# A change to a kernel

A Trainium2 kernel in raw Bass. Each change is traced through the code before it is run; then its result is given, and at the end why.

## The inputs

From the reference program:

~~~python
D_MODEL = 1024
BATCH = 1
SEQ = 1024
DEPTH = 1
CTX_LEN = 256
GRID_W = 64
D_MIX = D_MODEL
W_A = D_MIX // 4
W_B = D_MIX // 4
W_C = D_MIX // 4
W_D = D_MIX - W_A - W_B - W_C
MLSTM_HEADS = 4
MLSTM_HD = W_A // MLSTM_HEADS
MLSTM_CHUNK = 64
SGU_GROUPS = 4
SGU_GD = W_B // SGU_GROUPS
SGU_CHUNK = 128
CONV_WIDTH = 31
CONV_PAD = CONV_WIDTH // 2
S5_P = 16
S5_GROUPS = W_D // S5_P
S5_N = 64
D_FF = -(-8 * D_MODEL // (3 * 256)) * 256
ALPHA = (2 * DEPTH) ** 0.25
BETA = (8 * DEPTH) ** -0.25
LN_EPS = 1e-5
OFF_B = 4 * W_A + 4 * MLSTM_HEADS
OFF_C = OFF_B + 2 * W_B
OFF_D = OFF_C + 2 * W_C
P_IN = OFF_D + W_D
_first_inputs = first_inputs
_narrow_inputs = first_inputs
EPS = 1e-6
CONV_WIDTH_2 = 4
MIX_WIDTH = 2 * D_MODEL
ATT_HEAD_DIM = 64
ATT_WIDTH = MIX_WIDTH // 4
ATT_HEADS = ATT_WIDTH // ATT_HEAD_DIM
Q_BLOCK = 128
SSD_HEAD_DIM = 64
SSD_WIDTH = MIX_WIDTH // 2
SSD_HEADS = SSD_WIDTH // SSD_HEAD_DIM
SSD_GROUPS = 2
SSD_STATE = 128
SSD_CHUNK = 128
DT_MIN = 0.001
def setup_inputs(seed=0):
    out = dict(first_inputs(seed))
    for name, value in second_inputs(seed + 1).items():
        if name != "x":
            out[name + "_2"] = value
    return out
def setup_inputs(seed=0):
    import zlib
    import numpy as np
    out = dict(_drawn_inputs(seed))
    spreads = {}
    factors = {'s5_glu_b': 8.0,
     'norm_g_2': 6.458,
     'q_norm_g_2': 8.0,
     'k_norm_g_2': 8.0,
     'forget_b_2': 8.0,
     'ssd_conv_b_2': 64.0,
     'ssd_dt_bias_2': 2.919,
     'ssd_d_2': 200.0,
     'ssd_norm_g_2': 47.361,
     'lru_conv_b_2': 8.0,
     'lru_w_a_2': 6.585,
     'lru_b_a_2': 200.0,
     'lru_w_x_2': 3.319,
     'lru_b_x_2': 64.0}
    for name, (base, spread) in spreads.items():
        noise = np.random.default_rng([zlib.crc32(name.encode()), seed]).standard_normal(out[name].shape)
        drawn = base * np.exp(spread * noise) if base else spread * noise
        out[name] = jnp.asarray(drawn.astype(out[name].dtype))
    for name, factor in factors.items():
        out[name] = (out[name] * factor).astype(out[name].dtype)
    return out
~~~

## The kernel

This version passes the check below. Parts that the changes do not touch are left out, as marked.

~~~python
import math
from contextlib import ExitStack, contextmanager
import concourse.bass as bass
from concourse import mybir
P = 128
F32 = mybir.dt.float32
ALU = mybir.AluOpType
ACT = mybir.ActivationFunctionType
AX = mybir.AxisListType.X
PSB = 512
D = 1024
KT = D // P
T = 1024
NT = T // P
HALF = 512
# ... lines 16 to 18 left out
HEADS, HD = 4, 64
# ... lines 20 to 32 left out
ALPHA = 2.0 ** 0.25
LN_EPS = 1e-5
EPS = 1e-6
ATT_W, ATT_H, ATT_HD = 512, 8, 64
SSD_W, SSD_H, SSD_P, SSD_G, SSD_N, SSD_C = 1024, 16, 64, 2, 128, 128
# ... lines 38 to 45 left out
XL_OFF = DT_OFF + SSD_H
ZL_OFF = XL_OFF + LRU_W
# ... lines 48 to 60 left out
    def view(self, at, *shape, parts=P):
        n = math.prod(shape)
        assert at + n <= self.size, (at, shape)
        if at < X0:
            assert at + n <= X0
            v = self.t[0:parts, at:at + n]
        else:
            v = self.work[0:parts, at - X0:at - X0 + n]
        if len(shape) == 2:
            v = v.rearrange("p (a b) -> p a b", b=shape[1])
        elif len(shape) == 3:
            v = v.rearrange("p (a b c) -> p a b c", b=shape[1], c=shape[2])
        return v
# ... lines 74 to 80 left out
COL = {}
# ... lines 82 to 84 left out
        COL[_name] = (_at, _n)
# ... lines 86 to 94 left out
M_WX = M_SC2 + 8
M_SMALL = M_WX + 32
# ... lines 97 to 120 left out
            def _(pool):
                first = free[0]
                for a, b in zip(free, free[1:] + [None]):
                    if b != a + 1:
                        pool.sem_clear(range(first, a + 1))
                        first = b
        used_semaphores[0] = 0
def semaphores(nc, S, ctx, prefix, names):
    n = len(names.split())
    if S.group is None:
        clear_if_used_up(nc, n)
    used_semaphores[0] += n
    return Named({n: ctx.enter_context(nc.semaphore(f"{prefix}_{n}")) for n in names.split()})
# ... lines 134 to 160 left out
def rounded(nc, S, name, at, *shape):
    return nc.alloc_sbuf_tensor_at(name, [P, *shape], FR, offset=S.base + 4 * at)
def psum(nc, ctx, name, *shape):
    return ctx.enter_context(nc.psum_tensor(name, [P, *shape], F32))
def col(S, name, i=0, n=1, parts=slice(0, P)):
    at, _ = COL[name]
# ... lines 167 to 171 left out
        self.nc, self.S, self.chunks, self.ring, self.rows = nc, S, list(range(first, last)), ring, rows
# ... lines 173 to 186 left out
        def turn(n):
            pe.wait_ge(s.rowc, n + 1)
            for j in range(4):
                at = 2 * (4 * n + j)
                t = pe.transpose(self.turns[:, at:at + 2], self.rows[n % 2][:, j * P:(j + 1) * P],
                                 self.S.ident[0:2, 0:2])
            t.then_inc(s.turned, 1)
# ... lines 194 to 212 left out
        at, _ = COL["b_mod"]
# ... lines 214 to 220 left out
        A = S.arena
# ... lines 222 to 253 left out
            def _(act):
                for n in range(md.n):
                    md.load(act, w_mod, n)
                act.wait_ge(s.cols, 3)
                nc.scalar.activation(S.cs[:, :, 0], col(S, "c", 0, 8), ACT.Silu).then_inc(s.silu, 1)
                nc.scalar.activation(S.cs[:, :, 1], col(S, "c_ctx", 0, 8), ACT.Silu).then_inc(s.silu, 1)
                for b, (k, src, n0, n) in enumerate(turns):
                    if src is xtok:
                        act.wait_ge(s.turned, 3 + b + 1)
                        nc.scalar.activation(S.xT[:, k, n0 * P:(n0 + n) * P], ps[:, (3 + b) % B, 0:n * P], ACT.Copy,
                                             scale=ALPHA).then_inc(s.x_out, 1)
            @block.gpsimd
            def _(pool):
                pool.memset(S.ident, 0.0).then_inc(s.memset, 1)
                for m in (S.ones, S.t_le, S.t_ge, S.t_lt, S.t_gt):
                    pool.memset(m, 1.0).then_inc(s.memset, 1)
                pool.memset(S.mean, 1.0 / D).then_inc(s.memset, 1)
                pool.wait_ge(s.memset, 7)
                pool.affine_select(out=S.ident, in_=S.ident, compare_op=ALU.not_equal, fill=1.0, base=0,
                                   pattern=[[-1, P]], channel_multiplier=1).then_inc(s.masks, 1)
                for m, sign, op in ((S.t_le, 1, ALU.is_ge), (S.t_ge, -1, ALU.is_ge),
                                    (S.t_lt, 1, ALU.is_gt), (S.t_gt, -1, ALU.is_gt)):
                    pool.affine_select(out=m, in_=m, compare_op=op, fill=0.0, base=0, pattern=[[sign, P]],
                                       channel_multiplier=-sign).then_inc(s.masks, 1)
# ... lines 278 to 322 left out
class Chain:
    def __init__(self, engine, sem):
        self.engine, self.sem, self.n = engine, sem, 0
    def __call__(self, ins):
        ins.then_inc(self.sem, 1)
        self.n += 1
        self.engine.wait_ge(self.sem, self.n)
# ... lines 330 to 341 left out
    A = S.arena
# ... lines 343 to 362 left out
            def _(sp):
                sp.dma_start(bias, I["mlstm_gate_bias"].broadcast_to([P, 16])).then_inc(s.bias, 16)
# ... lines 365 to 438 left out
            def _(act):
                act.wait_ge(s.act, 1)
                nc.scalar.activation(e, e, ACT.Exp).then_inc(s.exped, 1)
                act.wait_ge(s.exped, 1)
                nc.scalar.activation(ln, e, ACT.Ln, bias=1.0).then_inc(s.exped, 1)
                act.wait_ge(s.act, 2)
                nc.scalar.activation(S.expn, S.expn, ACT.Exp, scale=-1.0).then_inc(s.exped, 1)
                act.wait_ge(s.low, 1)
                nc.scalar.activation(low, low, ACT.Exp).then_inc(s.exped, 1)
# ... lines 448 to 476 left out
def stage_mlstm(nc, I, S):
    A = S.arena
# ... lines 479 to 485 left out
    W = A.view(z, 4, 4 * P)
# ... lines 487 to 670 left out
def stage_mlstm_out(nc, I, S):
    A = S.arena
    h = S.htok
    NH = NT * HEADS
    flat = h.rearrange("p i h d -> p (i h) d")
    sq = A.view(SV0, NH, HD)
# ... lines 677 to 702 left out
            def _(act):
                act.wait_ge(s.root, 1)
                nc.scalar.activation(rs, rs, ACT.Sqrt).then_inc(s.root, 1)
            @block.tensor
            def _(pe):
                pe.wait_ge(s.dve, 7)
                for n in range(4):
                    c, half = n // 2, n % 2
                    for i in range(4):
                        t = pe.transpose(ps[:, n, i * P:(i + 1) * P],
                                         h[:, 4 * half + i, 2 * c:2 * c + 2, :].rearrange("p h d -> p (h d)"),
                                         S.ident)
                    t.then_inc(s.turned, 1)
# ... lines 716 to 729 left out
    A = S.arena
    V = Views()
    DT = 2 * KT
    NS = S5CC + S5C
    V.N_CA = 2 * DT * 9 * S5P
    V.CA0 = X0
    V.ca = [A.view(X0 + i * DT * 9 * S5P, DT, 9 * S5P) for i in range(2)]
    z = KC0 + DT * 9 * S5P
    V.pw = [A.view(z + i * DT * 9, 9, DT) for i in range(2)]
    z += 2 * DT * 9
    V.bb = [A.view(z + i * DT * S5P, DT, S5P) for i in range(2)]
    z += 2 * DT * S5P
    V.p = [A.view(z + i * DT, DT) for i in range(9)] + [A.view(WR0 + 10368 + i * DT, DT) for i in range(15)]
    assert z + 9 * DT <= SV0
    V.wv = [A.view(Z0 + i * 2048, DT, S5L * S5P) for i in range(2)]
    V.T = [A.view(SV0, S5G, P), A.view(X0 + V.N_CA, S5G, P)]
    V.Kb = A.view(U50, S5G, P)
    V.K = A.view(U5C0, S5G, P)
    V.wvT = [A.view(SV0 + i * 2048, DT, P) for i in range(2)]
    V.tab = [A.view(X0 + i * DT * NS, DT, NS) for i in range(2)]
    V.UT = A.view(X0 + 2 * DT * NS, S5G, S5C + 2 * S5CC)
    V.st = [A.view(SV0 + i * DT * NS, DT, NS) for i in range(2)]
    V.ca_back = Z0 + 6 * T
    V.w_back = WR0 + 4 * T
    V.yc = A.view(H0, S5L, W_MIX)
    V.ys = A.view(C0, 2, T)
    return V
def stage_front(nc, I, S):
    V = s5_views(S)
    A = S.arena
# ... lines 760 to 770 left out
    for i in range(NT):
        tok = slice(i * P, (i + 1) * P)
        jobs.append((lambda k, tok=tok: S.hT[:, k, tok], lambda k: wt[:, k, 272:528], P, 256, "sv", i))
    for i in range(NT):
        tok = slice(i * P, (i + 1) * P)
        jobs.append((lambda k, tok=tok: S.hT[:, k, tok], lambda k: wt[:, k, 0:272], P, 272, "vg", i))
    for i in range(NTC):
        tok = slice(i * P, (i + 1) * P)
        jobs.append((lambda k, tok=tok: S.ctxT[:, k, tok], lambda k: wt[:, k, 0:272], P, 272, "vg", NT + i))
# ... lines 780 to 783 left out
    for i in range(NTC):
        tok = slice(i * P, (i + 1) * P)
        jobs.append((lambda k, tok=tok: S.ctxT[:, k, tok], lambda k: wk[:, k, :], P, W_MIX, "kc", i))
# ... lines 787 to 789 left out
    at = SV0
# ... lines 791 to 802 left out
    G, GD = 4, 64
# ... lines 804 to 808 left out
    st, mv, var = A.view(z, NT, 6), A.view(z + 48, NT, 2), A.view(z + 64, NT)
# ... lines 810 to 812 left out
    with memory(S) as ctx:
# ... lines 814 to 820 left out
        pa = psum(nc, ctx, "fr_a", 2, PSB)
# ... lines 822 to 824 left out
        with block_of(nc, S) as block:
# ... lines 826 to 862 left out
            def _(pe):
# ... lines 864 to 873 left out
                def job(n):
                    sta, mov, rows, cols, kind, _ = jobs[n]
# ... lines 876 to 982 left out
            def _(pool):
                pool.memset(V.K, 0.0).then_inc(p.zeros, 1)
                pool.memset(V.Kb, 0.0).then_inc(p.zeros, 1)
# ... lines 986 to 1249 left out
def stage_s5(nc, I, S):
    V = s5_views(S)
    A = S.arena
# ... lines 1253 to 1266 left out
    with memory(S) as ctx:
# ... lines 1268 to 1271 left out
        po = psum(nc, ctx, "s6_o", 2, PSB)
# ... lines 1273 to 1276 left out
            def _(sp):
                sp.dma_start(A.view(V.w_back, 6 * T), S.spill[:, V.N_CA:]).then_inc(s.back, 16)
                def load(n):
                    if n >= 2:
                        sp.wait_ge(m.done, n - 1)
                    a = (MOD_H + n // 2) * HALF
                    sp.dma_start(ring[n % 2], w_mod[:, HK * (n % 2):HK * (n % 2) + HK, a:a + HALF])\
                        .then_inc((m.w0, m.w1)[n % 2], 16)
                load(0)
                load(1)
                sp.dma_start(A.view(V.ca_back, V.N_CA), S.spill[:, 0:V.N_CA]).then_inc(s.back, 16)
                for n in range(2, DT):
                    load(n)
# ... lines 1290 to 1352 left out
            def _(act):
                for b in range(4):
                    act.wait_ge(s.out, b + 1)
                    g0 = 8 * (b // 2) + b % 2
                    nc.scalar.activation(
                        V.yc.rearrange("c j (g p) -> c g j p", g=S5G)[:, g0:g0 + 7:2, :, :],
                        po[:, b % 2, :].rearrange("c (g j p) -> c g j p", g=4, j=S5L),
                        ACT.Gelu_apprx_tanh).then_inc(s.gelu, 1)
# ... lines 1361 to 1418 left out
    V = s5_views(S)
    A = S.arena
# ... lines 1421 to 1427 left out
            def _(sp):
                sp.dma_start(gw, I["s5_glu_w"].rearrange("l (k p) n -> p (l k) n", p=P)).then_inc(s.w, 16)
            @block.tensor
            def _(pe):
                pe.wait_ge(s.w, 16)
                for n in range(4):
                    m, h = n // 2, n % 2
                    for k in range(2):
                        mm = pe.matmul(ps[:, n, :], gw[:, k, m * P:(m + 1) * P], V.ys[:, k, h * HALF:(h + 1) * HALF],
                                       start=(k == 0), stop=(k == 1))
                    mm.then_inc(s.done, 1)
            @block.scalar
            def _(act):
                for n in range(4):
                    m, h = n // 2, n % 2
                    act.wait_ge(s.done, n + 1)
                    nc.scalar.activation(sig[:, m, h * HALF:(h + 1) * HALF], ps[:, n, :], ACT.Sigmoid,
                                         bias=col(S, "s5_glu_b", m)).then_inc(s.sig, 1)
            @block.vector
            def _(dve):
                for m in range(2):
                    dve.wait_ge(s.sig, 2 * m + 2)
                    nc.vector.tensor_tensor(S.yT[:, 6 + m, :], V.ys[:, m, :], sig[:, m, :], ALU.mult)
XC0 = C0
ZS0 = XC0 + 12 * T
XT0 = ZS0 + NT * SSD_W
BT0 = XT0 + NT * SSD_W
YY0 = BT0 + NT * SSD_G * SSD_N
SM0 = XC0 + 22 * T + 6 * KT * P * 11 // 8 + 4 * HALF + 400
# ... lines 1457 to 1463 left out
def stage_back(nc, I, S):
    here = lambda name, at, *shape: nc.alloc_sbuf_tensor_at(name, [P, *shape], F32, offset=S.base + 4 * at)
    h_part = S.first_half
    at = X0 + TILE8
# ... lines 1468 to 1487 left out
    kept = S.kept[1].rearrange("p (k t) -> p k t", t=T)
# ... lines 1489 to 1508 left out
    with ExitStack() as ctx:
        s = semaphores(nc, S, ctx, "bk", "x0 x1 raw0 raw1 hi lo used y_hi y_lo out h_hi t h_lo x silu mult hid_hi hid_lo"
                                         " acc sums centered squared var root sqrt rs scaled final sent0 sent1 scaled2 hh rest")
        raw, xs, sent = (s.raw0, s.raw1), (s.x0, s.x1), (s.sent0, s.sent1)
        pi = psum(nc, ctx, "bk_in", 4, PSB)
        others = psum(nc, ctx, "bk_out", 4, PSB)
        po, pn = others[:, 0:2, :], others[:, 2:4, :]
        next_part = SsdProjection(nc, I, S, ctx, pi, others, [w_raw[:, i].rearrange("p k c -> p (k c)") for i in range(2)],
                                  s.lo, s.used, s.hid_lo, sent)
        with nc.Block() as block:
            @block.sync
            def _(sp):
                for n in range(LAST):
                    if n >= 2:
                        sp.wait_ge(s.lo, n - 1)
                    kt, src = piece(n)
                    sp.dma_start(w_raw[:, n % 2, 0:kt, :], src).then_inc(raw[n % 2], 16)
                next_part.sync(sp)
# ... lines 1527 to 1619 left out
            def _(act):
# ... lines 1621 to 1650 left out
                def root(g):
                    act.wait_ge(s.root, g + 1)
                    nc.scalar.activation(rs, rs, ACT.Sqrt).then_inc(s.sqrt, 1)
                def h_hi(half, k):
                    act.wait_ge(s.scaled, KT * half + k + 1)
                    nc.scalar.activation(h_part[:, 0, k, :], r[:, k, cut[half]], ACT.Identity, bias=S.h_b[:, k:k + 1],
                                         scale=S.h_w[:, k:k + 1]).then_inc(s.h_hi, 1)
                def x(half, k):
                    act.wait_ge(s.h_lo, KT * half + k + 1)
                    nc.scalar.activation(r[:, k, cut[half]], r[:, k, cut[half]], ACT.Identity, bias=S.x_b[:, k:k + 1],
                                         scale=S.x_w[:, k:k + 1]).then_inc(s.x, 1)
# ... lines 1662 to 1674 left out
                def into_block_2(half, k):
                    act.wait_ge(s.scaled2, KT * half + k + 1)
                    nc.scalar.activation(S.h2(0, k, half * HALF, HALF), r[:, k, cut[half]], ACT.Copy,
                                         scale=col(S, "norm_g_2", k)).then_inc(s.hh, 1)
# ... lines 1679 to 1744 left out
            def _(dve):
# ... lines 1746 to 1781 left out
                def root(g, bank=1, eps=LN_EPS):
# ... lines 1783 to 1788 left out
                def scale(half, ks):
# ... lines 1790 to 1818 left out
                def out(half, m):
                    dve.wait_ge(s.x, KT * half + m + 1)
                    dve.wait_ge(s.used, first_of(half) + IN + 2 * m + 2)
                    nc.vector.scalar_tensor_tensor(out=r[:, m, cut[half]], in0=po[:, m % 2, :],
                                                   scalar=S.mod[:, m + 40, 0:1], in1=r[:, m, cut[half]],
                                                   op0=ALU.mult, op1=ALU.add).then_inc(s.out, 1)
# ... lines 1825 to 1953 left out
    A = S.arena
    V = Views()
    V.dtok, V.dt, V.adt, V.et, V.e, V.ln, V.ww = (A.view(SM0 + 128 * i, NT, SSD_H) for i in range(7))
    V.dtb, V.alog, V.dsk = (A.view(SM0 + 896 + 16 * i, SSD_H) for i in range(3))
    V.ea, V.ds = (A.view(M_SMALL + 128 * i, NT, SSD_H) for i in range(2))
# ... lines 1959 to 1962 left out
        self.nc, self.I, self.S, self.ps, self.pt, self.raw = nc, I, S, ps, pt, raw
        self.raw_taken, self.slot_taken, self.small_free, self.stored = raw_taken, slot_taken, small_free, stored
        A = S.arena
        self.w = I["w_in_2"].rearrange("l (k p) n -> p (l k) n", p=P)
        self.V = ssd_small(S)
        self.xc = A.view(XC0, 12, T)
        self.pads = [A.view(ZS0 + j * (T + 4), T + 4) for j in range(4)]
        self.zs = A.view(ZS0, NT, SSD_W)
        self.xt = A.view(XT0, NT, SSD_W)
# ... lines 1972 to 2008 left out
        s, w, V = self.s, self.w, self.V
# ... lines 2010 to 2030 left out
        s, S, u = self.s, self.S, self.unit(n, h)
# ... lines 2032 to 2043 left out
        s, S, ps, pt = self.s, self.S, self.ps, self.pt
# ... lines 2045 to 2091 left out
        nc, s, V = self.nc, self.s, self.V
# ... lines 2093 to 2138 left out
        nc, S, s, V = self.nc, self.S, self.s, self.V
        taps = lambda m, k: col(S, "ssd_conv_w_2", 12 * k + m)
        step = Chain(dve, s.dve)
# ... lines 2142 to 2176 left out
def stage_lru(nc, I, S):
    A = S.arena
    w = I["w_in_2"].rearrange("l (k p) n -> p (l k) n", p=P)
    xc, r, g, m2 = (A.view(Z0 + i * 4 * T, 4, T) for i in range(4))
    W = Pieces(nc, S, "lj", Z0 + 16 * T, 4, T)
    bd = A.view(W.end, 8, P)
    e, ln, ww, cl = (A.view(W.end + T + i * 4, 4) for i in range(4))
# ... lines 2184 to 2186 left out
    off = [XL_OFF + m * P for m in range(4)] + [ZL_OFF + m * P for m in range(4)]
    keep = S.kept_mix[1].rearrange("p (m t) -> p m t", t=T)
    with memory(S) as ctx:
# ... lines 2190 to 2192 left out
        pg = psum(nc, ctx, "lr_ps", 4, PSB)
# ... lines 2194 to 2341 left out
def stage_project_att(nc, I, S):
    A = S.arena
# ... lines 2344 to 2346 left out
    W = Pieces(nc, S, "aj", VB0 + 6 * T, 4, 4 * FW)
# ... lines 2348 to 2351 left out
    sq = A.view(W.end + 2 * T, T)
    fw = [A.view(W.end + 3 * T + i * 64, NT, ATT_H) for i in range(4)]
    f, e, ln, ww = fw
# ... lines 2355 to 2364 left out
    with memory(S) as ctx:
# ... lines 2366 to 2370 left out
        with block_of(nc, S) as block:
# ... lines 2372 to 2389 left out
            def _(pe):
                def mean(m):
                    pe.wait_ge(s.squared, m + 1)
                    if m:
                        pe.wait_ge(s.eps, m)
                    for h in range(2):
                        mm = pe.matmul(pm[:, h, :], S.blk, sq[:, h * HALF:(h + 1) * HALF], start=True, stop=True)
                    mm.then_inc(s.mean, 1)
# ... lines 2398 to 2430 left out
            def _(act):
# ... lines 2432 to 2436 left out
                def root(m):
# ... lines 2438 to 2517 left out
def stage_attention(nc, I, S):
    A = S.arena
    NP, G = ATT_H // 2, 4
# ... lines 2521 to 2523 left out
    mix = A.view(MA0, 4, T)
# ... lines 2525 to 2531 left out
    inv = A.view(ML0 + 2 * T, 2, HALF)
    MR = rounded(nc, S, "at_MR", ML0 + 3 * T, 2, HALF)
    at = C0 + T
    ones_r = rounded(nc, S, "at_ones", at, P)
    ident_r = rounded(nc, S, "at_ident", at + 128, P)
    late_r = rounded(nc, S, "at_late", at + 256, P)
    early_r = rounded(nc, S, "at_early", at + 384, P)
# ... lines 2539 to 2575 left out
    with memory(S) as ctx:
        s = semaphores(nc, S, ctx, "at", "set ct ctc q_d q_a consts scores logits m hi x turned mr soft exped pv num sums to"
                                         " fro0 fro1 rec away bcast zaed inv out back")
# ... lines 2579 to 2581 left out
        po = psum(nc, ctx, "at_o", 2, PSB)
# ... lines 2583 to 2592 left out
        with block_of(nc, S) as block:
            @block.sync
            def _(sp):
                sp.dma_start(A.view(H0, TILE8), S.kept_mix[0]).then_inc(s.back, 16)
                for n in range(H - 1):
                    sp.wait_ge(s.sums, 2 * n + 2)
                    for e in range(2):
                        sp.dma_start(S.sums[0][n, e:e + 1, :], sm[64 - 64 * e:65 - 64 * e, n % 2, :]).then_inc(s.to, 16)
                    sp.wait_ge(s.to, 32 * n + 32)
                    if n >= 2:
                        sp.wait_ge(s.away, 16 * n - 16)
                    sp.dma_start(r16[:, n % 2, :], S.sums[0][n].rearrange("e (q s) -> (e q) s", s=64))\
                        .then_inc(fro[n % 2], 16)
                sp.wait_ge(s.back, 16)
# ... lines 2607 to 2679 left out
            def _(act):
# ... lines 2681 to 2692 left out
                for n, kind, u in order:
                    if kind == "turn":
# ... lines 2695 to 2697 left out
                        nc.scalar.activation(MR[:, n % 2, :], pr[:, banks[(n, "turn")] % 3, :], ACT.Copy).then_inc(s.mr, 1)
                    elif kind == "soft":
# ... lines 2700 to 2704 left out
                        for e in range(2):
                            act.wait_ge(s.soft, 2 * k + e + 1)
                            nc.scalar.activation(PT[:, 2 * (k % 3) + e, a:HALF], pw[:, (2 * k + e) % 3, a:HALF],
                                                 ACT.Exp, bias=ct[:, j, 2 * p + e:2 * p + e + 1]).then_inc(s.exped, 1)
                        if j == 0 and n:
                            numerators(n - 1)
                        if j == 1 and g == 1 and p < NP - 2:
                            nc.scalar.activation(qk_r[p + 2][:, :], qk[:, p + 2, :], ACT.Copy).then_inc(s.q_a, 1)
                        if j == 3 and g == 1 and p < NP - 2:
                            nc.scalar.activation(qk_r[6 + p][:, :], qk[:, 6 + p, :], ACT.Copy).then_inc(s.q_a, 1)
                numerators(H - 1)
                for e in range(2):
                    nc.scalar.activation(inv[part[e], (H - 1) % 2, :], po[part[1 - e], e, :], ACT.Copy).then_inc(s.num, 1)
            @block.gpsimd
            def _(pool):
                pool.memset(ones_r[:, :].bitcast(F32), 1.0).then_inc(s.set, 1)
                for n, (p, g) in enumerate(halves):
# ... lines 2722 to 2724 left out
                    if n < H - 1:
# ... lines 2726 to 2736 left out
                        pool.tensor_tensor(mix[:, p, cut], num[:, n % 2, :], inv[:, n % 2, :], ALU.mult).then_inc(s.out, 1)
            @block.vector
            def _(dve):
                step = Chain(dve, s.hi)
# ... lines 2741 to 2744 left out
                nc.vector.tensor_copy(ident_r[:, :], S.ident)
                nc.vector.tensor_scalar(late_r[:, :], S.t_ge, -1.0, 1e30, ALU.add, ALU.mult)
                nc.vector.tensor_scalar(early_r[:, :], S.t_le, -1.0, 1e30, ALU.add, ALU.mult)
                for e in range(2):
                    nc.vector.tensor_tensor(pick_r[rows[e], :], S.ident[rows[e], 64 * e:64 * e + 8],
                                            S.ident[rows[e], 64 * e + 32:64 * e + 40], ALU.add)
                step(nc.vector.memset(X, 0.0))
                step(nc.vector.memset(mx, -3.0e38))
                for e in range(2):
                    nc.vector.tensor_tensor(c_r[64 * e + 32:64 * e + 40, :], S.crow, c_r[0:8, :].bitcast(F32),
                                            ALU.subtract).then_inc(s.consts, 1)
                nc.vector.tensor_copy(qk_r[1][:, :], qk[:, 1, :]).then_inc(s.q_d, 1)
                def sums(n):
# ... lines 2758 to 2760 left out
                    for e in range(2):
                        row = slice(64 - 64 * e, 65 - 64 * e)
                        nc.vector.tensor_copy(sm[row, n % 2, :], po[row, e, :]).then_inc(s.sums, 1)
                def reciprocals(n):
                    dve.wait_ge(fro[n % 2], 16 * (n // 2 + 1))
                    nc.vector.reciprocal(r16[:, n % 2, :], r16[:, n % 2, :]).then_inc(s.rec, 1)
                for n, kind, u in order:
                    if kind == "max":
# ... lines 2769 to 2771 left out
                        for e in range(2):
                            dve.wait_ge(s.scores, 2 * k + e + 1)
                            nc.vector.tensor_reduce(mx[:, n % 2, i % G, e, c:c + 1], pr[:, banks[(n, u, e)] % 3, 0:w], AX,
                                                    ALU.max).then_inc(s.logits, 1)
                        if u == scores_of(n)[-1]:
# ... lines 2777 to 2782 left out
                            xs = X[:, G * (n % 2):G * (n % 2) + G, :].rearrange("p i (e r) -> p i e r", e=2)
                            nc.vector.tensor_copy(xs[:, :, :, 0], hi32[:, n % 2, :, :])
                            nc.vector.tensor_tensor(xs[:, :, :, 1], nm[:, n % 2, :, :], hi32[:, n % 2, :, :],
                                                    ALU.subtract).then_inc(s.x, 1)
                    elif kind == "soft":
                        p, g, j = u
                        if j == 0 and n >= 2:
                            reciprocals(n - 2)
                        if j == 1 and n:
                            sums(n - 1)
                reciprocals(H - 2)
                n, (p, g) = H - 1, halves[H - 1]
                dve.wait_ge(s.num, 2 * H + 2)
                nc.vector.reciprocal(inv[:, n % 2, :], inv[:, n % 2, :]).then_inc(s.inv, 1)
                dve.wait_ge(s.inv, 1)
                dve.wait_ge(s.zaed, H)
                nc.vector.tensor_tensor(mix[:, p, g * HALF:(g + 1) * HALF], num[:, n % 2, :], inv[:, n % 2, :], ALU.mult)
def stage_ssd(nc, I, S):
    A = S.arena
    NC, HG = T // SSD_C, SSD_H // SSD_G
    zs = A.view(ZS0, NT, SSD_W)
    xt = A.view(XT0, NT, SSD_W)
    bt = A.view(BT0, NT, SSD_G * SSD_N)
    xc = A.view(XC0, 12, T)
    V = ssd_small(S)
# ... lines 2808 to 2851 stand in the diff
                    if c:
                        pool.wait_ge(s.seg, 4 * c)
# ... lines 2854 to 2966 stand in the diff
    w = I["w_out_2"].rearrange("l (k p) n -> p (l k) n", p=P)
    HI = [rounded(nc, S, f"fo_hi{i}", Z0 + 4 * i * T, 4, T) for i in range(4)]
    LO = [rounded(nc, S, f"fo_lo{i}", H0 + 4 * i * T, 4, T) for i in range(4)]
    W = Pieces(nc, S, "fo", Z0 + 16 * T, 2, 2 * T)
    x2 = [A.view(C0 + i * T, T) for i in range(2)]
    r = A.view(W.end, T)
    ot = [A.view(W.end + T + i * T, NT, P) for i in range(2)]
    assert W.end + 3 * T <= SIZE
    kept = S.kept[1].rearrange("p (k t) -> p k t", t=T)
    out = S.out.rearrange("b (i p) f -> p (b i) f", p=P)
    slots = list(range(4)) + list(range(8, 16)) + list(range(4, 8))
    ready = {q: n + 1 for n, q in enumerate(slots)}
    def moving(v, k, h):
        if k < 4 or k >= 12:
            return v[2 if k < 4 else 3][:, k % 4, h * HALF:(h + 1) * HALF]
        return v[h][:, :, (k - 4) * P:(k - 3) * P]
    order = list(range(4, 12)) + list(range(4)) + list(range(12, 16))
    with memory(S) as ctx:
        s = semaphores(nc, S, ctx, "fo", "r0 r1 hi lo lru mhi mlo done x0 x1 sum turned copied o0 o1")
        ps = psum(nc, ctx, "fo_ps", 4, PSB)
        pt = psum(nc, ctx, "fo_t", 4, PSB)
        raw, xs, sent = (s.r0, s.r1), (s.x0, s.x1), (s.o0, s.o1)
        with block_of(nc, S) as block:
            @block.sync
            def _(sp):
# ... lines 2992 to 2996 left out
                sp.dma_start(A.view(ML0, 4 * T), S.kept_mix[1]).then_inc(s.lru, 16)
                load(1)
                for n in range(KT):
# ... lines 3000 to 3002 left out
                    sp.dma_start(x2[n % 2], kept[:, n, :]).then_inc(xs[n % 2], 16)
                    if n >= 2:
                        sp.wait_ge(s.copied, 2 * n - 2)
                        sp.dma_start(out[:, :, (n - 2) * P:(n - 1) * P], ot[n % 2]).then_inc(sent[n % 2], 16)
                for n in range(KT, KT + 2):
                    sp.wait_ge(s.copied, 2 * n - 2)
                    sp.dma_start(out[:, :, (n - 2) * P:(n - 1) * P], ot[n % 2]).then_inc(sent[n % 2], 16)
                for n in range(2):
                    sp.wait_ge(sent[n], 16 * KT // 2)
            @block.tensor
            def _(pe):
                def turn(n):
                    pe.wait_ge(s.sum, 2 * n + 2)
                    if n >= 2:
                        pe.wait_ge(s.copied, 2 * n - 2)
                    for i in range(NT):
                        t = pe.transpose(pt[:, 2 * (n % 2) + i // 4, (i % 4) * P:(i % 4 + 1) * P], r[:, i * P:(i + 1) * P],
                                         S.ident)
                    t.then_inc(s.turned, 1)
                for n in range(KT):
                    pe.wait_ge(s.lo, n + 1)
                    part = [W.part_of(n, a, MT, P) for a in range(2)]
                    for h in range(2):
# ... lines 3026 to 3035 left out
                        if n and h == 0:
                            turn(n - 1)
                turn(KT - 1)
            @block.scalar
            def _(act):
# ... lines 3041 to 3045 left out
                def copy(n):
                    act.wait_ge(s.turned, n + 1)
                    if n >= 2:
                        act.wait_ge(sent[n % 2], 16 * (n // 2))
# ... lines 3050 to 3053 left out
                for n, q in enumerate(slots):
# ... lines 3055 to 3058 left out
                    nc.scalar.activation(HI[q // 4][:, q % 4, :], A.view(H0 + q * T, T), ACT.Copy).then_inc(s.mhi, 1)
# ... lines 3060 to 3090 left out
    A = S.arena
    S.xT = A.view(X0, KT, T)
    S.ctxT = A.view(C0, KT, TC)
    S.z = A.view(Z0, Z_TILES, T)
    S.kct = A.view(KC0, NTC, W_MIX)
    S.vt = A.view(VT0, (NT + NTC) * HEADS, HD + 1)
    S.gates = A.view(GT0, NT + NTC, 16)
    S.sv = A.view(SV0, NT, W_MIX)
    S.u5 = A.view(U50, S5G, S5L, S5P)
    S.u5c = A.view(U5C0, S5G, S5L, S5P)
    S.htok = A.view(Z0 + 10 * T, NT * HEADS, HD).rearrange("p (i h) d -> p i h d", h=HEADS)
    S.crow = A.view(C0, T)[0:ATT_H, :]
def build(nc, I, out, upto=99, dumps=()):
    used_semaphores[0] = 0
    with ExitStack() as ctx:
        S = Views()
        S.group = None
        S.base = -(-nc.sbuf_base // 32) * 32
        arena = ctx.enter_context(nc.sbuf_tensor("arena", [P, X0], F32))
        A = S.arena = Arena(arena, SIZE)
        S.ident, S.ones, S.mean, S.t_le, S.t_ge, S.t_lt, S.t_gt, S.blk = (
            A.view(m, P) for m in (M_IDENT, M_ONES, M_MEAN, M_TLE, M_TGE, M_TLT, M_TGT, M_BLK))
        S.cols = A.view(M_COLS, N_COLS)
        S.mod = A.view(M_MOD, 48, 2)
        S.cs = A.view(M_CS, KT, 2)
        S.sc1 = A.view(M_SC1, KT, 2)
        S.sc2 = A.view(M_SC2, KT)
        S.x_w, S.x_b, S.h_w, S.h_b = (A.view(M_WX + 8 * i, KT) for i in range(4))
        S.hT = A.view(H0, KT, T)
        S.yT = S.hT
        S.a = A.view(M_SMALL, NT + NTC, 8)
        S.expn = A.view(M_SMALL + 80, NT, 8)
        S.u = A.view(M_SMALL + 144, NT + NTC, 8)
        S.w_in = A.view(M_SMALL + 224, NT, 8).rearrange("p i (e a d) -> p i e a d", e=2, a=2)
        S.floor = A.view(M_SMALL + 288, NT, 8).rearrange("p i (e a d) -> p i e a d", e=2, a=2)
        S.decay = A.view(M_SMALL + 352, NT, 4)
        S.M = [A.view(H0 + d * T, T)[0:8, :] for d in range(2)]
        S.out = out
        S.kept = [nc.dram_tensor(f"kept_{i}", (P, TILE8), F32, kind="Internal").ap() for i in range(2)]
        S.spill = nc.dram_tensor("spilled", (P, 10752), F32, kind="Internal").ap()
        S.sums = [nc.dram_tensor(f"sums_{i}", (2 * ATT_H, 2, HALF), F32, kind="Internal").ap() for i in range(2)]
        S.kept_mix = [nc.dram_tensor(f"kept_mix_{i}", (P, k * T), F32, kind="Internal").ap() for i, k in enumerate((8, 4))]
        S.first_half = rounded(nc, S, "h_part", X0, 2, KT, HALF)
        S.second_half = rounded(nc, S, "h2_part", H0, KT, T)
        S.h2 = lambda part, k, at, n: S.first_half[:, part, k, at:at + n] if at < HALF else \
# ... lines 3136 to 3149 left out
                            def _(sp):
                                sp.dma_start(d, A.view(at, k)).then_inc(sd, 16)
                                sp.wait_ge(sd, 16)
# ... lines 3153 to 3168 left out
~~~

## The check

Each version is built for the chip and then run in the instruction-level simulator with its race detector on. The run must end, and the outputs must be finite and agree with the reference within bounds. A version can fail by a data race, a semaphore race, a deadlock, NaN or inf, wrong values, a read of memory that it has not written, or a refusal by the build. The simulator fills memory that was never written with NaN and refuses most reads of bytes that still belong to an earlier tile. The race detector takes semaphore waits and drains, with what follows from them, as order. Queue order serves between TensorE's matmuls and transposes, except in the row-tile case below; on another engine it does not order a compute instruction's write after an earlier compute instruction's read, whatever the distance. It also counts as data races, when nothing orders them, two engines on one PSUM bank and 32-partition quadrant, reads included; two matmuls from different row tiles of one tiling mode into one bank and quadrant; and two Pool instructions in which different Q7 cores both read or both write the same 16 partitions, the cores being counted from each operand's start partition. A wait on an engine's compute instruction covers its earlier compute instructions. Most reads of SBUF or PSUM bytes last written under another tensor's name are refused, padding included.

## Change 1, to the kernel above

~~~diff
--- before.py
+++ after.py
@@ -2808,44 +2808,35 @@
     dt, adt, ea, ds, et, dsk = V.dt, V.adt, V.ea, V.ds, V.et, V.dsk
     at = XC0
     R = A.view(at, SSD_H, P)
-    E = A.view(at + 2048, SSD_H, P)
-    gm = A.view(at + 4096, SSD_G, P)
-    xdt = A.view(at + 4352, SSD_W)
-    xds = A.view(at + 5376, SSD_W)
-    st = A.view(at + 6400, SSD_W)
-    yy = A.view(YY0, SSD_W)
-    y2 = A.view(YY0 + 1024, SSD_W)
-    ms = A.view(M_SMALL + 256, 2)
-    mix = A.view(ZS0, NT, SSD_W)
+    E = [A.view(at + 2048 * (1 + i), SSD_H, P) for i in range(2)]
+    xds = A.view(at + 6144, SSD_W)
+    st = A.view(at + 7168, SSD_W)
+    yy = [A.view(YY0 + i * 1024, SSD_W) for i in range(2)]
+    at = YY0 + 2048
+    ident_r = rounded(nc, S, "ss_ident", at, P)
+    early_r = rounded(nc, S, "ss_early", at + 128, P)
+    diag = A.view(at + 256, 2, P)
+    ms = A.view(M_SMALL + 256, NC, 2)
+    assert at + 512 <= SM0
+    bh = lambda v: v.unsqueeze(2).broadcast_to([P, SSD_H, SSD_P])
+    hd = lambda v: v.rearrange("p (h d) -> p h d", d=SSD_P)
+    flat = lambda v: v.rearrange("p a b -> p (a b)")
+    gn, _ = COL["ssd_norm_g_2"]
     with memory(S) as ctx:
-        s = semaphores(nc, S, ctx, "ss", "dve sent R G gm seg E M xdt xds Y off st_mm st upd y_ok sq ms root"
-                                      " gated turned out n")
-        pa = psum(nc, ctx, "ss_a", 4, PSB)
+        s = semaphores(nc, S, ctx, "ss", "consts sent R skip xdt xds G seg E M offs decayed added Y summed y_ok kept st_mm"
+                                      " upd sq ms root inv diag turned outa outd")
+        pa = psum(nc, ctx, "ss_a", 3, PSB)
+        pg = psum(nc, ctx, "ss_g", PSB)
         pd = psum(nc, ctx, "ss_d", 2, PSB)
         po = psum(nc, ctx, "ss_o", 2, PSB)
         with block_of(nc, S) as block:
             @block.sync
             def _(sp):
                 for c in range(NC):
-                    sp.wait_ge(s.out, c + 1)
-                    sp.dma_start(S.kept_mix[0][:, c * SSD_W:(c + 1) * SSD_W], mix[:, c, :]).then_inc(s.sent, 16)
+                    sp.wait_ge(s.outa, 4 * c + 4)
+                    sp.wait_ge(s.outd, c + 1)
+                    sp.dma_start(S.kept_mix[0][:, c * SSD_W:(c + 1) * SSD_W], zs[:, c, :]).then_inc(s.sent, 16)
                 sp.wait_ge(s.sent, 16 * NC)
-            @block.scalar
-            def _(act):
-                for c in range(NC):
-                    for q in range(4):
-                        act.wait_ge(s.seg, 4 * c + q + 1)
-                        if c:
-                            act.wait_ge(s.Y, c)
-                        nc.scalar.activation(E[:, 4 * q:4 * q + 4, :],
-                                             pa[:, q, :].rearrange("p (h l) -> p h l", l=P), ACT.Exp)\
-                            .then_inc(s.E, 1)
-                    act.wait_ge(s.y_ok, c + 1)
-                    for g in range(2):
-                        nc.scalar.activation(y2[:, g * HALF:(g + 1) * HALF], yy[:, g * HALF:(g + 1) * HALF],
-                                             ACT.Square, accum_out=ms[:, g:g + 1]).then_inc(s.sq, 1)
-                    act.wait_ge(s.ms, c + 1)
-                    nc.scalar.activation(ms, ms, ACT.Sqrt).then_inc(s.root, 1)
             @block.gpsimd
             def _(pool):
                 for c in range(NC):
@@ -2854,113 +2845,168 @@
                     pool.tensor_tensor(R, S.t_le.unsqueeze(1).broadcast_to([P, SSD_H, P]),
                                        adt[:, c, :].unsqueeze(2).broadcast_to([P, SSD_H, P]), ALU.mult)\
                         .then_inc(s.R, 1)
+                    if c >= 2:
+                        pool.wait_ge(s.sq, 2 * c - 2)
+                    pool.tensor_tensor(hd(yy[c % 2]), hd(xt[:, c, :]), bh(dsk), ALU.mult).then_inc(s.skip, 1)
+                    pool.wait_ge(s.skip, c + 1)
+                    pool.tensor_tensor(hd(xt[:, c, :]), hd(xt[:, c, :]), bh(dt[:, c, :]), ALU.mult).then_inc(s.xdt, 1)
+                    pool.wait_ge(s.xdt, c + 1)
                     if c:
                         pool.wait_ge(s.st_mm, c)
-                    pool.tensor_tensor(xdt.rearrange("p (h d) -> p h d", d=SSD_P),
-                                       xt[:, c, :].rearrange("p (h d) -> p h d", d=SSD_P),
-                                       dt[:, c, :].unsqueeze(2).broadcast_to([P, SSD_H, SSD_P]), ALU.mult)\
-                        .then_inc(s.xdt, 1)
-                    pool.wait_ge(s.xdt, c + 1)
-                    pool.tensor_tensor(xds.rearrange("p (h d) -> p h d", d=SSD_P),
-                                       xdt.rearrange("p (h d) -> p h d", d=SSD_P),
-                                       ds[:, c, :].unsqueeze(2).broadcast_to([P, SSD_H, SSD_P]), ALU.mult)\
-                        .then_inc(s.xds, 1)
+                    pool.tensor_tensor(hd(xds), hd(xt[:, c, :]), bh(ds[:, c, :]), ALU.mult).then_inc(s.xds, 1)
             @block.tensor
             def _(pe):
-                def turn(c):
-                    pe.wait_ge(s.gated, c + 1)
-                    for k in range(8):
-                        t = pe.transpose(pd[:, k // 4, (k % 4) * P:(k % 4 + 1) * P], yy[:, k * P:(k + 1) * P],
-                                         S.ident)
-                    t.then_inc(s.turned, 1)
-                for c in range(NC):
+                def decays(c):
                     tok = slice(c * P, (c + 1) * P)
                     if c:
-                        pe.wait_ge(s.upd, c)
+                        pe.wait_ge(s.M, 2 * c)
                     for g in range(SSD_G):
-                        mm = pe.matmul(po[:, 0, g * P:(g + 1) * P], xc[:, 8 + g, tok], xc[:, 10 + g, tok],
+                        mm = pe.matmul(pg[:, g * P:(g + 1) * P], xc[:, 8 + g, tok], xc[:, 10 + g, tok],
                                        start=True, stop=True)
                     mm.then_inc(s.G, 1)
                     pe.wait_ge(s.R, c + 1)
                     for q in range(4):
-                        pe.matmul(pa[:, q, :], S.t_gt, R[:, 4 * q:4 * q + 4, :].rearrange("p h l -> p (h l)"),
-                                  start=True, stop=True).then_inc(s.seg, 1)
+                        u = 4 * c + q
+                        if u >= 3:
+                            pe.wait_ge(s.E, u - 2)
+                        pe.matmul(pa[:, u % 3, :], S.t_gt, R[:, 4 * q:4 * q + 4, :].rearrange("p h l -> p (h l)"),
+                                  start=True, stop=False)
+                        pe.matmul(pa[:, u % 3, :].rearrange("p (h l) -> p h l", l=P), ident_r[:, :],
+                                  early_r[:, :].unsqueeze(1).broadcast_to([P, 4, P]), start=False, stop=True)\
+                            .then_inc(s.seg, 1)
+                def turn(c):
+                    pe.wait_ge(s.diag, 2 * c + 2)
+                    for k in range(8):
+                        t = pe.matmul(pd[:, k // 4, (k % 4) * P:(k % 4 + 1) * P], zs[:, c, k * P:(k + 1) * P],
+                                      diag[:, k // 4, :], start=True, stop=True)
+                    t.then_inc(s.turned, 1)
+                pe.wait_ge(s.consts, 2)
+                decays(0)
+                for c in range(NC):
+                    tok = slice(c * P, (c + 1) * P)
+                    if c + 1 < NC:
+                        decays(c + 1)
                     if c:
-                        turn(c - 1)
-                    pe.wait_ge(s.gm, c + 1)
-                    if c:
+                        pe.wait_ge(s.upd, c)
                         for g in range(SSD_G):
                             mm = pe.matmul(po[:, g, :], xc[:, 10 + g, tok], st[:, g * HALF:(g + 1) * HALF],
                                            start=True, stop=True)
-                        mm.then_inc(s.off, 1)
-                    pe.wait_ge(s.M, c + 1)
+                        mm.then_inc(s.offs, 1)
                     pe.wait_ge(s.xdt, c + 1)
-                    if c:
-                        pe.wait_ge(s.out, c)
+                    if c >= 2:
+                        pe.wait_ge(s.outa, 4 * c - 4)
+                        pe.wait_ge(s.outd, c - 1)
                     for h in range(SSD_H):
+                        if h % HG == 0:
+                            pe.wait_ge(s.M, 2 * c + h // HG + 1)
                         o = pd[:, h // HG, (h % HG) * SSD_P:(h % HG + 1) * SSD_P]
-                        mm = pe.matmul(o, E[:, h, :], xdt[:, h * SSD_P:(h + 1) * SSD_P], start=True, stop=True)
+                        mm = pe.matmul(o, E[c % 2][:, h, :], xt[:, c, h * SSD_P:(h + 1) * SSD_P], start=True, stop=True)
                     mm.then_inc(s.Y, 1)
                     pe.wait_ge(s.xds, c + 1)
-                    pe.wait_ge(s.n, c + 1)
+                    if c:
+                        pe.wait_ge(s.added, c)
                     for g in range(SSD_G):
                         mm = pe.matmul(po[:, g, :], bt[:, c, g * P:(g + 1) * P], xds[:, g * HALF:(g + 1) * HALF],
                                        start=True, stop=True)
                     mm.then_inc(s.st_mm, 1)
+                    if c:
+                        pe.wait_ge(s.y_ok, c + 1)
+                        turn(c - 1)
+                pe.wait_ge(s.outa, 4 * NC - 4)
+                pe.wait_ge(s.outd, NC - 1)
                 turn(NC - 1)
+            @block.scalar
+            def _(act):
+                def decays(c):
+                    for q in range(4):
+                        u = 4 * c + q
+                        act.wait_ge(s.seg, u + 1)
+                        if c >= 2:
+                            act.wait_ge(s.Y, c - 1)
+                        nc.scalar.activation(E[c % 2][:, 4 * q:4 * q + 4, :],
+                                             pa[:, u % 3, :].rearrange("p (h l) -> p h l", l=P), ACT.Exp)\
+                            .then_inc(s.E, 1)
+                def out(c):
+                    act.wait_ge(s.turned, c + 1)
+                    for k in range(4):
+                        nc.scalar.activation(zs[:, c, k * P:(k + 1) * P], pd[:, 0, k * P:(k + 1) * P], ACT.Copy,
+                                             scale=S.cols[:, gn + k:gn + k + 1]).then_inc(s.outa, 1)
+                decays(0)
+                for c in range(NC):
+                    if c >= 2:
+                        out(c - 2)
+                    if c + 1 < NC:
+                        decays(c + 1)
+                    for g in range(2):
+                        act.wait_ge(s.y_ok, c + 1)
+                        nc.scalar.activation(yy[c % 2][:, g * HALF:(g + 1) * HALF], zs[:, c, g * HALF:(g + 1) * HALF],
+                                             ACT.Square, accum_out=ms[:, c, g:g + 1]).then_inc(s.sq, 1)
+                    act.wait_ge(s.ms, c + 1)
+                    nc.scalar.activation(ms[:, c, :], ms[:, c, :], ACT.Sqrt).then_inc(s.root, 1)
+                out(NC - 2)
+                out(NC - 1)
             @block.vector
             def _(dve):
-                step = Chain(dve, s.dve)
-                bh = lambda v: v.unsqueeze(2).broadcast_to([P, SSD_H, SSD_P])
-                hd = lambda v: v.rearrange("p (h d) -> p h d", d=SSD_P)
+                nc.vector.tensor_copy(ident_r[:, :], S.ident).then_inc(s.consts, 1)
+                nc.vector.tensor_scalar(early_r[:, :], S.t_le, -1.0, 1e30, ALU.add, ALU.mult).then_inc(s.consts, 1)
+                def products(c):
+                    dve.wait_ge(s.G, c + 1)
+                    for g in range(SSD_G):
+                        dve.wait_ge(s.E, 4 * c + 2 * g + 2)
+                        e = E[c % 2][:, g * HG:(g + 1) * HG, :]
+                        nc.vector.tensor_tensor(e, e, pg[:, g * P:(g + 1) * P].unsqueeze(1).broadcast_to([P, HG, P]),
+                                                ALU.mult).then_inc(s.M, 1)
+                def norm(c):
+                    dve.wait_ge(s.root, c + 1)
+                    nc.vector.reciprocal(ms[:, c, :], ms[:, c, :]).then_inc(s.inv, 1)
+                    dve.wait_ge(s.inv, c + 1)
+                    if c:
+                        dve.wait_ge(s.turned, c)
+                    for g in range(2):
+                        nc.vector.tensor_scalar(diag[:, g, :], S.ident, ms[:, c, g:g + 1], None, ALU.mult)\
+                            .then_inc(s.diag, 1)
                 def out(c):
                     dve.wait_ge(s.turned, c + 1)
-                    gn, _ = COL["ssd_norm_g_2"]
-                    nc.vector.tensor_tensor(mix[:, c, :].rearrange("p (k t) -> p k t", t=P),
-                                            pd[:, :, :].rearrange("p a (k t) -> p (a k) t", t=P),
-                                            S.cols[:, gn:gn + 8].unsqueeze(2).broadcast_to([P, 8, P]), ALU.mult)\
-                        .then_inc(s.out, 1)
+                    nc.vector.tensor_tensor(zs[:, c, HALF:].rearrange("p (k t) -> p k t", t=P),
+                                            pd[:, 1, :].rearrange("p (k t) -> p k t", t=P),
+                                            S.cols[:, gn + 4:gn + 8].unsqueeze(2).broadcast_to([P, 4, P]), ALU.mult)\
+                        .then_inc(s.outd, 1)
+                def mean(c):
+                    dve.wait_ge(s.sq, 2 * c + 2)
+                    nc.vector.tensor_scalar(ms[:, c, :], ms[:, c, :], 1.0 / HALF, EPS, ALU.mult, ALU.add).then_inc(s.ms, 1)
+                products(0)
                 for c in range(NC):
-                    dve.wait_ge(s.G, c + 1)
-                    nc.vector.tensor_tensor(gm, po[:, 0, 0:2 * P].rearrange("p (g l) -> p g l", l=P),
-                                            S.t_le.unsqueeze(1).broadcast_to([P, SSD_G, P]), ALU.mult)\
-                        .then_inc(s.gm, 1)
-                    dve.wait_ge(s.gm, c + 1)
-                    for g in range(SSD_G):
-                        dve.wait_ge(s.E, 4 * c + 2 * g + 2)
-                        k = nc.vector.tensor_tensor(E[:, g * HG:(g + 1) * HG, :], E[:, g * HG:(g + 1) * HG, :],
-                                                    gm[:, g, :].unsqueeze(1).broadcast_to([P, HG, P]), ALU.mult)
-                    k.then_inc(s.M, 1)
+                    y = yy[c % 2]
+                    if c >= 2:
+                        out(c - 2)
+                    if c + 1 < NC:
+                        products(c + 1)
+                    dve.wait_ge(s.skip, c + 1)
                     if c:
-                        out(c - 1)
-                    step(nc.vector.tensor_tensor(hd(yy), hd(xt[:, c, :]), bh(dsk), ALU.mult))
-                    if c:
-                        dve.wait_ge(s.off, c)
-                        dve.wait_ge(s.ms, c)
-                        step(nc.vector.tensor_tensor(hd(y2), hd(po[:, :, :].rearrange("p a b -> p (a b)")),
-                                                     bh(ea[:, c, :]), ALU.mult))
-                        nc.vector.memset(V.ww[:, 0, 0:1], 0.0).then_inc(s.n, 1)
-                        step(nc.vector.tensor_tensor(yy, yy, y2, ALU.add))
+                        norm(c - 1)
+                        dve.wait_ge(s.offs, c)
+                        nc.vector.tensor_tensor(hd(flat(po[:, :, :])), hd(flat(po[:, :, :])), bh(ea[:, c, :]), ALU.mult)\
+                            .then_inc(s.decayed, 1)
+                        dve.wait_ge(s.decayed, c)
+                        nc.vector.tensor_tensor(y, y, flat(po[:, :, :]), ALU.add).then_inc(s.added, 1)
+                        nc.vector.tensor_tensor(hd(st), hd(st), bh(et[:, c, :]), ALU.mult).then_inc(s.kept, 1)
+                        dve.wait_ge(s.added, c)
                     else:
-                        nc.vector.memset(V.ww[:, 0, 0:1], 0.0).then_inc(s.n, 1)
+                        nc.vector.memset(V.ww[:, 0, 0:1], 0.0).then_inc(s.kept, 1)
                     dve.wait_ge(s.Y, c + 1)
-                    step(nc.vector.tensor_tensor(yy, yy, pd[:, :, :].rearrange("p a b -> p (a b)"), ALU.add))
-                    nc.vector.tensor_tensor(yy, yy, zs[:, c, :], ALU.mult).then_inc(s.y_ok, 1)
+                    nc.vector.tensor_tensor(flat(pd[:, :, :]), flat(pd[:, :, :]), y, ALU.add).then_inc(s.summed, 1)
+                    dve.wait_ge(s.summed, c + 1)
+                    nc.vector.tensor_tensor(zs[:, c, :], flat(pd[:, :, :]), zs[:, c, :], ALU.mult).then_inc(s.y_ok, 1)
                     dve.wait_ge(s.st_mm, c + 1)
                     if c:
-                        step(nc.vector.tensor_tensor(hd(st), hd(st), bh(et[:, c, :]), ALU.mult))
-                        k = nc.vector.tensor_tensor(st, st, po[:, :, :].rearrange("p a b -> p (a b)"), ALU.add)
+                        dve.wait_ge(s.kept, c + 1)
+                        k = nc.vector.tensor_tensor(st, st, flat(po[:, :, :]), ALU.add)
                     else:
-                        k = nc.vector.tensor_copy(st, po[:, :, :].rearrange("p a b -> p (a b)"))
+                        k = nc.vector.tensor_copy(st, flat(po[:, :, :]))
                     k.then_inc(s.upd, 1)
-                    dve.wait_ge(s.sq, 2 * c + 2)
-                    nc.vector.tensor_scalar(ms, ms, 1.0 / HALF, EPS, ALU.mult, ALU.add).then_inc(s.ms, 1)
-                    dve.wait_ge(s.root, c + 1)
-                    step(nc.vector.reciprocal(ms, ms))
-                    for g in range(2):
-                        k = nc.vector.tensor_scalar(yy[:, g * HALF:(g + 1) * HALF], yy[:, g * HALF:(g + 1) * HALF],
-                                                    ms[:, g:g + 1], None, ALU.mult)
-                    k.then_inc(s.gated, 1)
+                    mean(c)
+                norm(NC - 1)
+                out(NC - 2)
                 out(NC - 1)
 def stage_out(nc, I, S):
     A = S.arena
~~~

### Trace

1. The hunks, in order.
   - Buffers: `E` becomes two slots, `yy` two slots, `gm`, `xdt`, `y2` and `mix` go. `xds` and `st` move. `ident_r`, `early_r` and `diag` are new, and `ms` is per chunk.
   - Semaphores and PSUM: a new name list. `pa` has 3 banks, `pg` 1, `pd` 2, `po` 2.
   - SP: waits `outa` and `outd`, stores `zs`.
   - Pool: adds `skip` into `yy[c % 2]`, scales `xt` in place, then makes `xds`.
   - PE: `decays` runs one chunk ahead with an added mask matmul. The transpose becomes a matmul against `diag`.
   - ACT: `decays`, squares into `yy`, `out` for half of the channels.
   - DVE: constants, `products`, `norm`, `out`, and sums made in place in PSUM.

2. Space. From XC0 the layout is R 0–2048, E 2048–6144, `xds` 6144–7168, `st` 7168–8192. The matmuls read `xc[:, 8 + g]` and `xc[:, 10 + g]`, which start at 8192, so live xc tiles are untouched. YY0 is XC0+30720. The new constants and `diag` take 32768–33280, and SM0 is 22528+8448+2048+400 = 33424, so the assert holds. `ms` takes M_SMALL+256 to 272, beyond `ea` and `ds`, which end at 256; `S.decay` shows that the area reaches at least 384. Banks: 3+1+2+2 = 8, exactly the eight the Trainium skill's PSUM page gives.

3. New names. `ss_ident` and `ss_early` are both written whole by DVE, two increments of `consts`, and `pe.wait_ge(s.consts, 2)` precedes `decays(0)`. `diag` is written in `norm`, and `turn` waits `diag` at 2c+2. `yy[c % 2]` is written by Pool before DVE reads it, through `skip` at c+1. These reads close.

4. Is the mask right? `early_r` is 0 where `t_le` is 1 and -1e30 elsewhere. The identity matmul adds `early_r[s, l]` to each head's 128 columns, so masked entries become exp(-1e30) = 0, which replaces `gm`'s factor. The first matmul starts the full 512-column bank and the second accumulates over the same columns. The F32 pair and the rounded pair each keep matching operands. Values agree.

5. Is `pa` reused safely? For u = 3, PE waits E at 1, so bank 0's Exp of u = 0 is done. For u = 31, the wait is 29, which covers u = 28, the same bank 1. `pg`: `decays(c)` waits M at 2c, both products of chunk c-1. The two starts in the `pg` bank clear only bits, and neither group accumulates afterwards.

6. Does a slot of `E` get overwritten too early? ACT at c = 2 waits Y at 1, the Y of chunk 0. At c = 7 it waits 6, the Y of chunk 5. PE itself waits M before reading E, so the DVE write is covered as well.

7. Pool. R waits seg at 4c. `yy` waits sq at 2c-2: for c = 2 this is 2, both squares of chunk 0; for c = 7 it is 12, chunk 5. Those squares follow y_ok, hence the DVE reads of `yy`. The in-place `xt` waits skip at c+1, `xds` waits xdt at c+1 and st_mm at c. DVE no longer reads `xt`. All operands start at partition 0, so the Q7 cores keep to their own partitions, and no Pool operand is in PSUM.

8. `po`. For c = 1 PE waits upd at 1, so DVE has read chunk 0's state. The offs matmuls write both banks. DVE waits offs at 1, scales in place, waits decayed at 1, and adds into `y` with added. PE waits added at 1 before the state matmuls. `st` is scaled after offs, so PE has read it. The final add waits st_mm at 2 and kept at 2, which counts the memset of c = 0. At c = 7 the numbers are offs 7, decayed 7, added 7, kept 8. They match. Each Vector instruction here has at most one PSUM input and fp32 output, which the Trainium skill's PSUM page allows.

9. `pd` holds Y and turned tiles by turns. PE at c = 1 writes Y(1) after upd 1, which follows y_ok(0) on DVE. Then `turn(0)` waits y_ok 2, so Y(1) has been consumed. At c = 2, Y(2) waits outa 4 and outd 1: `turn(0)` evacuated. At c = 7 the waits are 24 and 6, chunks 0–5. Last, `turn(7)` waits 28 and 7. ACT reads bank 0 and DVE bank 1 during `out`, so they do not collide.

10. `zs` is now the gated tile and later the output. y_ok writes it, ACT squares it, and PE reads it in `turn`. Both `out` functions wait turned. Does the ACT write follow its own earlier read by more than queue order? sq, then mean, root, norm, diag, turned give a semaphore chain back to ACT, and the DVE write follows through the same chain. SP stores after outa 4c+4 and outd c+1. The product `zs.T @ diag` gives the channel-by-token tile scaled by 1/rms, with `diag[:, k // 4]` the right group for 512 channels. Column gn+k matches k.

11. `ms`: squares write two columns, mean waits sq 2c+2, ACT waits ms, DVE waits root and then inv. `diag` is rewritten only after turned at c, which means turns 0 to c-1 finished.

12. Can it stall? First trip: PE `decays(1)` needs M 2 and R 2. DVE `products(0)` precedes the loop, and Pool's R(1) needs seg 4 from `decays(0)`. Then DVE `products(1)` needs ACT `decays(1)`, which needs no Y. Middle trip c = 3: PE `decays(4)` needs M 8, from `products(3)` in DVE trip 2, and R 5. Pool reaches R(4) after st_mm 3, from PE trip 2. ACT `decays(4)` needs Y 3 from PE trip 2 and first `out(1)`, whose `turn(1)` is in PE trip 2. That turn needs y_ok 3 and diag 4, both in DVE trip 2.

13. Last trip: PE trip 7 runs no decays; `turn(6)` needs diag 14 from `norm(6)` in DVE trip 7 and y_ok 8. `norm(7)` needs root 8 and turned 7. Then DVE `out(6)` and ACT `out(6)` supply outd 7 and outa 28, freeing `turn(7)`, which has diag 16. ACT's `out(6)` follows its root of chunk 7, which needs ms 8 from `mean(7)`, before DVE's `norm(7)`. No cycle appears.

14. Weighing. The riskiest new access is Y(c) into `pd`, shared with turned tiles. It is closed by `pe.wait_ge(s.outa, 4 * c - 4)` with `outd`, and by `pe.wait_ge(s.y_ok, c + 1)` before `turn(c - 1)`. Residual doubt is over whether left-out code keeps anything in the 512 columns below SM0, and over the mixed-precision accumulation group. The forecast is a pass.

Verdict before the run: it passes the check (chance of passing: 86 in 100).

### Result

The version passed the check. It also gave the right result on a Trainium2 chip.

## Why change 1 passed

A near version failed with a data race:

~~~text
PsumBankConflict: PSUM bank conflict (core 0): DVE READ(ss_g) and the earlier PE WRITE(ss_g) both use PSUM bank 3, partitions 0-31, and nothing orders them: the earlier instruction is PE instruction #6326 and engine DVE is only synchronized with PE instructions through #6320.
Prior Instruction I-11917 :  PE Matmult out=[dt.float32@ss_g_set+384:[[512, 128], [1, 128]]] in=[dt.float32@work_1_set+19584:[[42560, 128], [1, 128]], dt.float32@work_1_set+17536:[[42560, 128], [1, 128]]] start_tensor_calc=True stop_tensor_calc=True tile_size=(128, 128) tile_position=(0, 0)  update:S[ss_G]++1
[cut]
~~~

From that version to this one:

~~~diff
--- before.py
+++ after.py
@@ -2827,5 +2827,5 @@
                                       " upd sq ms root inv diag turned outa outd")
         pa = psum(nc, ctx, "ss_a", 3, PSB)
-        pg = psum(nc, ctx, "ss_g", 2, 256)
+        pg = psum(nc, ctx, "ss_g", PSB)
         pd = psum(nc, ctx, "ss_d", 2, PSB)
         po = psum(nc, ctx, "ss_o", 2, PSB)
@@ -2859,8 +2859,8 @@
                 def decays(c):
                     tok = slice(c * P, (c + 1) * P)
-                    if c >= 2:
-                        pe.wait_ge(s.M, 2 * c - 2)
+                    if c:
+                        pe.wait_ge(s.M, 2 * c)
                     for g in range(SSD_G):
-                        mm = pe.matmul(pg[:, c % 2, g * P:(g + 1) * P], xc[:, 8 + g, tok], xc[:, 10 + g, tok],
+                        mm = pe.matmul(pg[:, g * P:(g + 1) * P], xc[:, 8 + g, tok], xc[:, 10 + g, tok],
                                        start=True, stop=True)
                     mm.then_inc(s.G, 1)
@@ -2877,5 +2877,4 @@
                 def turn(c):
                     pe.wait_ge(s.diag, 2 * c + 2)
-                    pe.wait_ge(s.kept, c + 1)
                     for k in range(8):
                         t = pe.matmul(pd[:, k // 4, (k % 4) * P:(k % 4 + 1) * P], zs[:, c, k * P:(k + 1) * P],
@@ -2956,5 +2955,5 @@
                         dve.wait_ge(s.E, 4 * c + 2 * g + 2)
                         e = E[c % 2][:, g * HG:(g + 1) * HG, :]
-                        nc.vector.tensor_tensor(e, e, pg[:, c % 2, g * P:(g + 1) * P].unsqueeze(1).broadcast_to([P, HG, P]),
+                        nc.vector.tensor_tensor(e, e, pg[:, g * P:(g + 1) * P].unsqueeze(1).broadcast_to([P, HG, P]),
                                                 ALU.mult).then_inc(s.M, 1)
                 def norm(c):
~~~

The easiest place to break is the score product G, which `decays(c + 1)` computes one chunk ahead while DVE may still be multiplying the previous one into `E`. `pg` is one PSUM bank. Before writing, PE now runs `if c:` `pe.wait_ge(s.M, 2 * c)`: at c = 1 it needs M 2, both products of chunk 0; at c = 7, M 14. DVE in turn waits `dve.wait_ge(s.G, c + 1)`.

The near version had `pg = psum(nc, ctx, "ss_g", 2, 256)`. Two halves of 256 fp32 are 1 KiB each, so both lie in one 2 KiB bank. Its wait was `2 * c - 2` and began only at c >= 2, so no M wait held back the chunk 1 G matmuls.

The message names a PE write at `ss_g_set+384`, which is half 1, g = 1, so an odd chunk, likely chunk 1. It puts it in bank 3, which follows the three banks of `pa`. The DVE read is likely the product of the other half for chunk 0.

The deciding rule is that two engines may not use one bank and quadrant unordered, disjoint columns included. The message applies it, and the Trainium skill's PSUM page states it for silicon. The near version on a chip: not run.

The trace in hindsight. The forecast was right. Step 5 decided it: `decays(c)` waits M at 2c, which is both products of chunk c-1, so no DVE read of the `pg` bank overlaps the next write. 

Step 14 named Y(c) into `pd` as the riskiest access, while the near version broke at `pg`; both are closed by printed waits.

The pass settles its two doubts, the columns below SM0 and the accumulation group of mixed operands, for this kernel in the simulator; the separate chip run gave the right result too. Step 14's first doubt concerned left-out lines.

To carry over. When one engine is moved a chunk ahead of another through a small PSUM tensor, work out whether its slots are whole banks. Two halves of one 2 KiB bank do not double-buffer, so the writer must still wait for the previous chunk's reader.
